# A change to a kernel

A Trainium2 kernel in raw Bass. Each change is traced through the code before it is run; then its result is given, and at the end why.

## The inputs

From the reference program:

~~~python
D_MODEL = 1024
BATCH = 1
SEQ = 1024
DEPTH = 1
GRID_W = 64
CTX_LEN = 256
N_BRANCH = 4
CONF_D = 512
CONF_K = 31
SSD_D = 768
SSD_HEADS = 12
SSD_HEAD_DIM = 64
SSD_GROUPS = 4
SSD_HPG = SSD_HEADS // SSD_GROUPS
SSD_STATE = 128
SSD_CONV_K = 3
SSD_CHUNK = 128
SSD_BC = SSD_GROUPS * SSD_STATE
SSD_XBC = SSD_D + 2 * SSD_BC
SSD_PROJ = SSD_D + SSD_XBC + 2 * SSD_HEADS
HY_D = 512
HY_ORDER = 2
HY_SHORT_K = 3
HY_EMB = 33
HY_BANDS = (HY_EMB - 1) // 2
HY_HID = 64
HY_N_FILT = HY_ORDER * 2 * HY_D
HY_MIN_DECAY = math.log(1e-2) / 1.5
HY_MAX_DECAY = math.log(1e-2) / 0.3
SC_D = 512
SC_K = 3
OFF_A = 0
OFF_B = OFF_A + 2 * CONF_D
OFF_C = OFF_B + SSD_PROJ
OFF_D = OFF_C + 3 * HY_D
OFF_G = OFF_D + 3 * SC_D
PROJ_TOTAL = OFF_G + N_BRANCH * D_MODEL
MOE_GROUPS = 4
MOE_EPG = 8
MOE_EXPERTS = MOE_GROUPS * MOE_EPG
MOE_TOP_K = 2
MOE_FF = 512
MOE_BLOCK = 128
DN_ALPHA = (2 * DEPTH) ** 0.25
DN_BETA = (8 * DEPTH) ** -0.25
LN_EPS = 1e-5
F32 = jnp.float32
~~~

The reference program's inputs, by name, type and shape:

~~~text
x: float32 [1, 1024, 1024]
c: float32 [1, 1024]
ctx: float32 [1, 256, 1024]
c_ctx: float32 [1024]
w_mod: float32 [1, 1024, 6144]
b_mod: float32 [1, 6144]
ln_g: float32 [1, 2, 1024]
ln_b: float32 [1, 2, 1024]
w_in: float32 [1, 1024, 10776]
conf_dw_w: float32 [1, 31, 512]
conf_dw_b: float32 [1, 512]
conf_ln_g: float32 [1, 512]
conf_ln_b: float32 [1, 512]
ssd_conv_w: float32 [1, 3, 1792]
ssd_conv_b: float32 [1, 1792]
ssd_a_log: float32 [1, 2, 12]
ssd_dt_bias: float32 [1, 2, 12]
ssd_d: float32 [1, 12]
ssd_norm_g: float32 [1, 768]
hy_short_w: float32 [1, 3, 1536]
hy_short_b: float32 [1, 1536]
hy_w1: float32 [1, 33, 64]
hy_b1: float32 [1, 64]
hy_w2: float32 [1, 64, 64]
hy_b2: float32 [1, 64]
hy_freq: float32 [1, 2, 64]
hy_w3: float32 [1, 64, 2048]
hy_bias: float32 [1, 2, 512]
sc_conv_w: float32 [1, 3, 512]
w_branch_a: float32 [1, 512, 1024]
w_branch_b: float32 [1, 768, 1024]
w_branch_c: float32 [1, 512, 1024]
w_branch_d: float32 [1, 512, 1024]
w_out: float32 [1, 1024, 1024]
rt_group_w: float32 [1, 1024, 4]
rt_group_b: float32 [1, 4]
rt_expert_w: float32 [1, 1024, 32]
rt_expert_b: float32 [1, 32]
ex_w_gate: float32 [1, 32, 1024, 512]
ex_w_up: float32 [1, 32, 1024, 512]
ex_w_down: float32 [1, 32, 512, 1024]
~~~

## The kernel

This version passes the check below. Parts that the changes do not touch are left out, as marked.

~~~python
import math
from dataclasses import dataclass
from contextlib import ExitStack, contextmanager
import numpy as np
import concourse.bass as bass
from concourse import mybir
F32 = mybir.dt.float32
F32R = mybir.dt.float32r
I32 = mybir.dt.int32
ALU = mybir.AluOpType
ACT = mybir.ActivationFunctionType
AX = mybir.AxisListType
P = 128
D = 1024
T = 1024
KT = D // P
TT = T // P
CTX = 256
# ... lines 19 to 21 left out
SSD_D = 768
HEADS = 12
GROUPS = 4
HPG = HEADS // GROUPS
HD = SSD_D // HEADS
CHUNKS = T // P
CTX_CHUNKS = CTX // P
SSD_CONV = (SSD_D + 2 * GROUPS * P) // P
HY_D = 512
HY_EMB = 33
# ... lines 32 to 36 left out
FF = 512
# ... lines 38 to 41 left out
RING = 4
# ... lines 43 to 49 left out
HY_ORDER = 2
# ... lines 51 to 60 left out
KEPT = 4
# ... lines 62 to 64 left out
    for step in CONV_STEPS:
# ... lines 66 to 69 left out
STEP_AT, CONV_ITEMS = step_items()
# ... lines 71 to 83 left out
COLS = {
# ... lines 85 to 103 left out
COL_AT, N_COLS = places(COLS)
# ... lines 105 to 146 left out
    for step in CONV_STEPS:
# ... lines 148 to 154 left out
    kt, n = w.shape[0] // P, w.shape[1] // P
# ... lines 156 to 162 left out
        self.eng, self.sem, self.start, self.steps = eng, sem, 0, 0
    def step(self, ins):
        ins.then_inc(self.sem, 1)
        self.steps += 1
        return ins
    def wait(self):
        self.eng.wait_ge(self.sem, self.start + self.steps)
    @contextmanager
    def turns(self, i, turns, per):
        before, steps = self.start, self.steps
# ... lines 173 to 176 left out
def item(array, n):
    return array[bass.ds(n, 1)].rearrange("o p n -> p (o n)")
# ... lines 179 to 181 left out
class Ring:
    def __init__(self, nc, ctx):
        self.nc = nc
        self.buf = ctx.enter_context(nc.sbuf_tensor("ring", [P, RING, KT * P], F32))
        self.rest = twin(nc, "ring", [P, RING, KT * P])
        self.landed = [ctx.enter_context(nc.semaphore(f"ring_landed{s}")) for s in range(RING)]
        self.freed = ctx.enter_context(nc.semaphore("ring_freed"))
        self.items = 0
# ... lines 190 to 196 left out
    def claim(self, n):
        base, self.items = self.items, self.items + n
        assert base % RING == 0 and n % RING == 0
        return base
# ... lines 201 to 203 left out
    def stream(self, sp):
        n = self.streamed
        self.streamed += 1
        base, count, source, regular = self.segments[n]
# ... lines 208 to 226 left out
        if n + 1 < len(self.segments):
            base, count, source, _ = self.segments[n + 1]
# ... lines 229 to 232 left out
    def done(self, item):
        return item + RING + 1
class Kernel:
    def __init__(self, nc, a, ctx):
        self.nc, self.a = nc, a
        self.ring = Ring(nc, ctx)
        sb = self.resident(ctx)
        self.uT = sb("uT", [P, KT, T])
        self.uT_rest = twin(nc, "uT", [P, KT, T])
        self.spare = sb("spare", [P, KT, T])
        self.uT_upper = twin(nc, "uT_upper", [P, KT, T])
        self.cols = sb("cols", [P, N_COLS])
# ... lines 245 to 249 left out
        self.ps = ctx.enter_context(nc.psum_tensor("ps", [P, 8, 512], F32))
    def resident(self, ctx):
        return lambda name, shape, dt=F32: ctx.enter_context(self.nc.sbuf_tensor(f"sb_{name}", shape, dt))
# ... lines 253 to 255 left out
    def const(self, name, i=0, n=None):
        at, end = CONST_AT[name]
        return self.consts[:, at + i:end if n is None else at + i + n]
# ... lines 259 to 262 left out
    def stage(self, name):
        nc, sems = self.nc, []
        with ExitStack() as ctx:
            def sb(n, shape, dt=F32):
                return ctx.enter_context(nc.sbuf_tensor(f"{name}_{n}", shape, dt))
            def sem(n):
                s = nc.alloc_semaphore(f"{name}_{n}")
                sems.append(s)
                return s
# ... lines 272 to 274 left out
    def split_product(self, slot, upper, x_rest, x_upper, out, cols, kt=KT, ready=None):
        lo, hi = cols
        for k in range(kt):
            weights = slice(k * P, (k + 1) * P)
            if ready is not None:
                ready(k)
            w = upper[:, slot % upper.shape[1], weights]
            parts = ((w, x_upper), (w, x_rest), (self.ring.rest[:, slot, weights], x_upper))
            for n, (weight, x) in enumerate(parts):
                last = self.nc.tensor.matmul(out, weight, x[:, k, lo:hi], start=(k == 0 and n == 0),
                                             stop=(k == kt - 1 and n == 2))
        return last
# ... lines 287 to 290 left out
    def product(self, slot, rhs, out, cols, kt=KT):
# ... lines 292 to 295 left out
def stage_front(k, q_tok, scratch, base_at):
    nc, a, ring, ps = k.nc, k.a, k.ring, k.ps
    kilo = 1024
    HM, COLS = HY_D // P, 32
# ... lines 300 to 306 left out
    with k.stage("front") as (sb, sem):
# ... lines 308 to 313 left out
        arg, whole, hid = at("arg", 88, [P, T // 2]), at("whole", 90, [P, T // 2]), at("hid", 92, [P, 2, T // 2])
# ... lines 315 to 317 left out
        featT, bias = at("featT", 112, [HY_EMB, T]), at("bias", 116, [1, HY_ORDER, HY_D])
# ... lines 319 to 321 left out
        upper = at("upper", 104, [P, 2, KT * P], F32R)
# ... lines 323 to 327 left out
        line = flat[:, 0:spot].rearrange("p (b t) -> p b t", b=2)
# ... lines 329 to 344 left out
        cast, w_split, blank, lined, hy_dve, convolved, shaped_ready, turned_mm, turned_ready = (sem(x) for x in (
# ... lines 346 to 351 left out
        def store(eng, n, done):
            kt, comp, o = units[n]
            eng.wait_ge(spec_ready, 2 * n + 2)
            for h in range(CH_HALVES):
                eng.dma_start(a["spectra"][(o * CH_HALVES + h) * KTILES + kt, :, comp, :, :],
                              spec[:, n % 2, :, h * HALF_C:(h + 1) * HALF_C]).then_inc(done, 16)
# ... lines 358 to 361 left out
        def sums_done(eng, n):
            if n % HY_ORDER:
                eng.wait_ge(ring.freed, ring.done(dft_base + n))
            else:
                eng.wait_ge(sums_mm, n // HY_ORDER + 1)
        def banks(m):
            return 2 * (m % 2)
        with nc.Block() as block:
            @block.sync
            def _(sp):
# ... lines 372 to 382 left out
                sp.dma_start(k.uT[:, :, :], a["xT"].rearrange("(k p) t -> p k t", p=P)).then_inc(x_in, 16)
# ... lines 384 to 388 left out
            def _(pe):
                def modulation(m):
# ... lines 391 to 399 left out
                    mm.then_inc(ring.freed, 1)
# ... lines 401 to 440 left out
                def project(m):
                    pe.wait_ge(w_split, m + 1)
# ... lines 443 to 449 left out
                    mm.then_inc(ring.freed, 1)
# ... lines 451 to 491 left out
                for n in range(len(units)):
# ... lines 493 to 510 left out
                    if last:
                        mm.then_inc(ring.freed, 1)
# ... lines 513 to 515 left out
                    block_sum(n, 1, slot + 1, 0, (2, 3, 6, 7)).then_inc(ring.freed if last else sums_mm, 1)
# ... lines 517 to 522 left out
            def _(act):
# ... lines 524 to 530 left out
                def modulated_rows(two):
                    act.wait_ge(ring.freed, ring.done(mod_base + 2 * two + 1))
                    nc.scalar.copy(mod_rows[:, 2 * two * P:2 * (two + 1) * P],
                                   ps[:, 6, 0:2 * P]).then_inc(mod_read, 1)
                def decay(i):
                    if i >= 4:
                        act.wait_ge(filt_read, 4 * (i // 2) - 5 + i % 2)
                    nc.scalar.activation(window[:, i % 4, :], deltas[:, :], ACT.Exp,
                                         scale=k.const("t01", tiles[i], 1)).then_inc(window_ready, 1)
# ... lines 540 to 561 left out
                for n in range(len(units)):
# ... lines 563 to 566 left out
                    for kt in split_at(n):
# ... lines 568 to 572 left out
                        nc.scalar.copy(k.uT_upper[:, kt, :], k.uT[:, kt, :]).then_inc(u_cast, 1)
# ... lines 574 to 583 left out
                for m in range(n_hy):
                    act.wait_ge(ring.freed, ring.done(hy_base + m))
# ... lines 586 to 589 left out
                    nc.scalar.copy(line[:, m % 2, 1:T + 1],
                                   ps[:, banks(m):banks(m) + 2, :].rearrange("p b n -> p (b n)")).then_inc(lined, 1)
# ... lines 592 to 602 left out
                    nc.scalar.activation(shaped[:, m % 2, :], conv[:, m % 2, :], ACT.Identity,
                                         bias=offset, scale=scale).then_inc(shaped_ready, 1)
# ... lines 605 to 611 left out
            def _(v):
# ... lines 613 to 637 left out
                for n, (t, o) in enumerate(halves):
# ... lines 639 to 652 left out
                    else:
                        v.sem_inc(filt_ready, 1)
# ... lines 655 to 666 left out
                tt(bias[:, :, :], bias[:, :, :], ps[0:1, 4:6, :], ALU.mult).then_inc(norm_read, 1)
                v.wait_ge(norm_read, 2)
                tt(k.norm[:, 1, :], k.norm[:, 0, :], k.col("hy_short_b", 0, 2 * HM), ALU.mult).then_inc(norm_read, 1)
                tt(even[0:1, 0, :, :], even[0:1, 0, :, :], bias[:, :, :], ALU.add).then_inc(bias_added, 1)
                for n in range(len(units)):
# ... lines 672 to 681 left out
                    v.sem_inc(sums_read, 1)
# ... lines 683 to 690 left out
                nc.vector.memset(line, 0.0).then_inc(blank, 1)
# ... lines 692 to 706 left out
def host_arrays(x, c, ctx, c_ctx, w_mod, b_mod, ln_g, ln_b, w_in, conf_dw_w, conf_dw_b, conf_ln_g, conf_ln_b,
# ... lines 708 to 721 left out
    cols = np.zeros((P, N_COLS), np.float32)
# ... lines 723 to 764 left out
def split_weights(k, act, v, base, m, upper, cast, w_split):
    nc, ring = k.nc, k.ring
    slot = m % RING
    if act is not None:
        ring.arrived(act, base, m // RING, slot)
        if m >= upper.shape[1]:
            act.wait_ge(ring.freed, ring.done(base + m - upper.shape[1]))
        nc.scalar.copy(upper[:, m % upper.shape[1], :], ring.buf[:, slot, :]).then_inc(cast, 1)
    if v is not None:
        v.wait_ge(cast, m + 1)
        nc.vector.tensor_tensor(ring.rest[:, slot, :], ring.buf[:, slot, :],
                                upper[:, m % upper.shape[1], :].bitcast(F32), ALU.subtract).then_inc(w_split, 1)
def ssd_scan_stages(k, merged):
    with ExitStack() as ctx:
        sb = k.resident(ctx)
        n = CHUNKS + CTX_CHUNKS
        dt = {name: sb("dt_" + name, [P, n, 2, HEADS]) for name in
              ("exp_cum", "dt_to_end", "total", "bias")}
        stage_ssd(k, dt, merged)
def stage_ssd(k, dt, scratch):
    nc, a, ring, ps = k.nc, k.a, k.ring, k.ps
    half, PAIR = SSD_D // 2, 2 * P
    FIRST = 11
# ... lines 788 to 796 stand in the diff
    spot, views = 0, []
    for w in (width + 2, width, width):
        views.append(flat[:, spot:spot + 2 * w].rearrange("p (b t) -> p b t", b=2))
        spot += 2 * w
    line, conv, shaped = views
    with k.stage("ssd") as (sb, sem):
        sb("arena", [P, ARENA // 4])
        base_at = nc.sbuf_base - ARENA
        def at_byte(name, spot, shape, dt=F32):
            return placed(nc, f"ssd_{name}", shape, dt, base_at + spot)
        upper, shaped_z = at_byte("upper", 0, [P, 2, KT * P], F32R), at_byte("shaped_z", 8192, [P, 2, T])
        turned = at_byte("turned", 16384, [P, 2, n_all, P])
        late = 27168
        uc, uc_rest = at_byte("uc", late, [P, KT, CTX]), at_byte("uc_rest", late, [P, KT, CTX], F32R)
        uc_upper = at_byte("uc_upper", late + 8192, [P, KT, CTX], F32R)
        small_at = late + 16384
        bias, a_log = at_byte("bias", small_at, [P, H2]), at_byte("a_log", small_at + 96, [P, H2])
        tmp, neg = at_byte("tmp", small_at + 192, [P, n_all, H2]), at_byte("neg", small_at + 1152, [P, n_all, H2])
        step, log_decay, log_step, to_end, cum = (
            at_byte(x, small_at + 2112 + 960 * q, [P, n_all, 2, HEADS])
# ... lines 817 to 823 stand in the diff
            "cast", "w_split", "lined", "dve", "convolved", "shaped_ready", "turned_mm", "turned_ready"))
        raw_ready, raw_turned, abs_ready, exp_ready, ln_ready, rate_ready = (sem(x) for x in (
            "raw_ready", "raw_turned", "abs_ready", "exp_ready", "ln_ready", "rate_ready"))
# ... lines 827 to 831 left out
        def banks(m):
            return 3 * (m % 2)
# ... lines 834 to 846 left out
        def wide(row):
            return row[:, :].unsqueeze(1).broadcast_to([P, n_all, H2])
        def heads(v):
            return v[:, :, :, :].rearrange("p c d h -> p c (d h)")
        def chunks_of(v):
            return v.rearrange("p (c h) -> p c h", c=n_all)
        def store_z(eng, m, done):
            t, at = turn_no(m), (m - 1 - convs) * P
# ... lines 855 to 861 stand in the diff
        off, skip = at_byte("off", 18432, [P, SSD_D]), at_byte("skip", 21504, [P, SSD_D])
        xs, xend = at_byte("xs", late, [P, 2, SSD_D]), at_byte("xend", late + 6144, [P, 2, SSD_D])
        b_tok = at_byte("b_tok", late + 12288, [P, 2, GROUPS * P])
        rows = at_byte("rows", late + 16384, [P, 2, HEADS * P], F32R)
        b_chan, c_chan = (at_byte(x, late + 28672 + 4096 * q, [P, 2, GROUPS, P]) for q, x in enumerate(("b_chan", "c_chan")))
        eye, ones = at_byte("eye", late + 36864, [P, P], F32R), at_byte("ones", late + 37376, [P, P], F32R)
        never = at_byte("never", late + 37888, [P, 2, PAIR], F32R)
        state_b, d_row = at_byte("state_b", late + 39936, [P, 2, SSD_D]), at_byte("d_row", late + 46080, [P, HEADS])
# ... lines 870 to 906 left out
        def load_state(eng, b, c, landed):
            eng.dma_start(xs[:, b, :], a["xbc_tok"][c, :, 0:SSD_D]).then_inc(landed, 16)
            eng.dma_start(b_tok[:, b, :], a["xbc_tok"][c, :, SSD_D:SSD_D + GROUPS * P]).then_inc(landed, 16)
        def load_out(eng, n, landed):
            c = chunk(n)
            for q, dst in enumerate((b_chan, c_chan)):
                src = a["xbc_chan"][GROUPS * q:GROUPS * (q + 1), :, c * P:(c + 1) * P]
                eng.dma_start(dst[:, n % 2, :, :], src.rearrange("g p t -> p g t")).then_inc(landed, 16)
# ... lines 915 to 920 stand in the diff
                sp.dma_start(d_row[:, :], k.row("ssd_d")).then_inc(d_in, 16)
                ring.stream(sp)
                for m in range(items - 2, items):
                    store_z(sp, m, last_out)
                for n in range(1, CHUNKS):
# ... lines 926 to 934 left out
                    sp.wait_ge(chan_out[b], 16 * sum(q % 2 == b for q in range(7, convs + 1)))
                    sp.wait_ge(tok_out[b], 16 * len(turn_order[:-2][b::2]))
# ... lines 937 to 964 stand in the diff
                    for d, tri in enumerate(("upto", "from")):
                        nc.tensor.matmul(cum_at[d], k.const(tri), log_decay[:, :, d, :], start=True, stop=True)
                    nc.tensor.matmul(total_at, k.ones[:, :], heads(log_decay), start=True, stop=True).then_inc(cum_mm, 1)
                def turn_cumulative():
                    pe.wait_ge(turned_ready, reads_until(convs + 1))
                    for f in range(2):
                        mm = nc.tensor.transpose(ps[0:CUMS, 6, f * P:(f + 1) * P],
                                                 cum[:, f * CHUNKS // 2:(f + 1) * CHUNKS // 2, :, :].rearrange(
                                                     "p c d h -> p (c d h)"), k.const("ident"))
                    mm.then_inc(cum_turned, 1)
                def turn(m):
# ... lines 976 to 986 left out
                    if with_ctx(m):
                        for c in range(CTX_CHUNKS):
                            mm = nc.tensor.transpose(ps[:, banks(m) + 2, CTX + c * P:CTX + (c + 1) * P],
                                                     shaped[:, m % 2, ctx_at + c * P:ctx_at + (c + 1) * P],
                                                     k.const("ident"))
# ... lines 992 to 999 left out
                def early_state(m):
                    if m:
# ... lines 1002 to 1008 stand in the diff
                    if m == turning + 2:
                        turn_cumulative()
                    for e in early_at(m)[:1]:
                        early_state(e)
                    if m >= 2 and turns(m - 1):
# ... lines 1014 to 1021 stand in the diff
                    if 6 * n + u >= 3:
                        pe.wait_ge(grown, 6 * n + u - 2)
# ... lines 1024 to 1038 left out
                    nc.tensor.matmul(ps[:, 3 + q, 0:half], k.const("ident"), skip[:, q * half:(q + 1) * half],
                                     start=True, stop=False)
# ... lines 1041 to 1055 left out
                pe.wait_ge(turned_ready, reads_until(items - 1) + 2)
# ... lines 1057 to 1085 left out
            def _(act):
# ... lines 1087 to 1105 left out
                for m in range(2):
                    split_weights(k, act, None, base, m, upper, cast, w_split)
                act.wait_ge(uc_in, 16)
                for kt in range(KT):
                    nc.scalar.activation(uc[:, kt, :], uc[:, kt, :], ACT.Identity, bias=k.mod[:, kt, 1:2],
                                         scale=k.mod[:, 8 + kt, 1:2]).then_inc(uc_shaped, 1)
                act.wait_ge(uc_shaped, KT)
# ... lines 1113 to 1119 stand in the diff
                nc.scalar.activation(neg[:, :, :], neg[:, :, :], ACT.Ln, bias=1.0).then_inc(ln_ready, 1)
# ... lines 1121 to 1127 stand in the diff
                        if m >= 3:
                            act.wait_ge(convolved, m - 2)
                        else:
                            act.wait_ge(dve, 1)
                        ins = nc.scalar.copy(line[:, b, 1:T + 1], both)
                        if with_ctx(m):
# ... lines 1134 to 1140 stand in the diff
                            nc.scalar.activation(heads(to_end), heads(to_end), ACT.Exp).then_inc(act_done, 1)
                            nc.scalar.activation(heads(dt["exp_cum"]), heads(cum), ACT.Exp).then_inc(act_done, 1)
                        if m >= 2 and turns(m - 1):
# ... lines 1144 to 1147 left out
                        nc.scalar.activation(shaped[:, b, 0:size], conv[:, b, 0:size], ACT.Silu,
                                             bias=k.col("ssd_conv_b", m - 1)).then_inc(shaped_ready, 1)
                    else:
                        free_shaped(m)
                        nc.scalar.activation(shaped_z[:, b, :], both, ACT.Silu).then_inc(shaped_ready, 1)
# ... lines 1153 to 1159 stand in the diff
                        act.wait_ge(raw_turned, 1)
                        nc.scalar.copy(eye[:, :], k.const("ident")).then_inc(rounded, 1)
                        nc.scalar.copy(ones[:, :], k.ones[:, :]).then_inc(rounded, 1)
                nc.scalar.preload_act_table(ACT.Exp)
                evacuate_turned(items - 1)
                act.wait_ge(dt_ready, 1)
                def grow(n, u):
# ... lines 1167 to 1173 left out
                    for d in range(2):
                        for e in range(2):
# ... lines 1176 to 1178 left out
                            ins = nc.scalar.activation(dst, ps[:, SEG[(6 * n + u) % 3], at_col:at_col + P], ACT.Exp,
                                                       bias=at("bias", chunk(n), d, h, h + 1))
                    ins.then_inc(grown, 1)
                for n in range(CHUNKS):
                    for u in range(6):
                        grow(n, u)
            @block.vector
# ... lines 1186 to 1203 stand in the diff
                tt(neg[:, :, :], tmp[:, :, :], neg[:, :, :], ALU.min).then_inc(abs_ready, 1)
                v.wait_ge(rate_ready, 1)
                ch.step(nc.vector.tensor_scalar(a_log[:, :], a_log[:, :], -1.0, None, ALU.mult))
                ch.wait()
                v.wait_ge(ln_ready, 1)
                nc.vector.scalar_tensor_tensor(out=heads(step), in0=tmp[:, :, :], scalar=0.0,
                                               in1=neg[:, :, :], op0=ALU.max, op1=ALU.add).then_inc(step_ready, 1)
                v.wait_ge(step_ready, 1)
                tt(heads(log_decay), heads(step), wide(a_log), ALU.mult).then_inc(decay_ready, 1)
# ... lines 1213 to 1248 left out
                def prepare():
# ... lines 1250 to 1254 left out
                    for d, kept in enumerate(("upto", "from")):
                        nc.vector.tensor_scalar(never[:, d, :].rearrange("p (e t) -> p e t", e=2),
                                                k.const(kept).unsqueeze(1).broadcast_to([P, 2, P]), 1.0, BIG, ALU.subtract,
                                                ALU.mult).then_inc(rounded, 1)
                for m in range(1, items):
                    if is_conv(m):
                        convolve(m)
                    for e in early_at(m):
                        early_state(e)
# ... lines 1264 to 1270 stand in the diff
                            nc.vector.tensor_copy(cum[:, :, d, :], chunks_of(cum_at[d])).then_inc(cum_read, 1)
                        v.wait_ge(cum_read, 2)
                        tt(heads(to_end), chunks_of(total_at), heads(cum), ALU.subtract).then_inc(cum_read, 1)
                        v.wait_ge(log_step_ready, 1)
                        ch.step(tt(heads(dt["bias"]), heads(log_step), heads(cum), ALU.subtract))
# ... lines 1276 to 1281 left out
                    if m == 3:
# ... lines 1283 to 1286 left out
                        v.sem_inc(dt_ready, 1)
                v.sem_inc(state_done, 1)
# ... lines 1289 to 1298 left out
                def take_off(n, d, dst):
                    v.wait_ge(off_mm, 2 * n + d + 1)
                    grown_by = at("exp_cum", chunk(n), d).rearrange("p (b h) -> p b h", b=2).unsqueeze(3)
                    tt(dst.rearrange("p (b h e) -> p b h e", b=2, e=HD),
                       halves(5).rearrange("p b (h e) -> p b h e", e=HD),
                       grown_by.broadcast_to([P, 2, 6, HD]), ALU.mult).then_inc(off_read, 1)
# ... lines 1305 to 1330 left out
                v.wait_ge(y_done, CHUNKS)
# ... lines 1332 to 1405 left out
def merge_part(k, name, sem, upper, y_upper, gates, prod, yT, yT_rest, kt, merged, norm=None, late=None, kept=0):
    nc, ring, ps, a = k.nc, k.ring, k.ps, k.a
    first, gated_tiles = prod is None, KT - kept
    base = ring.claim(KT + gated_tiles)
    gate_ready, prod_ready = sem(f"{name}_gate_ready"), sem(f"{name}_prod_ready")
    y_split, w_split, dve = sem(f"{name}_y_split"), sem(f"{name}_w_split"), sem(f"{name}_dve")
# ... lines 1412 to 1418 left out
    if late is not None:
        late, piece = late
# ... lines 1421 to 1436 left out
    def pool_program(pool):
# ... lines 1438 to 1445 left out
        if late is not None:
            pool.wait_ge(late_zero, 1)
            lo, hi = ROW_AT["b_late"]
            pool.dma_start(late[0:1, :, :].rearrange("p q n -> p (q n)"), a["rows"][:, lo:hi]).then_inc(late_b, 16)
# ... lines 1450 to 1454 left out
    def tensor_program(pe, free):
# ... lines 1456 to 1465 left out
        for i in range(KT):
            if i < 2:
                free(pe, 2 * i)
            if has_gate(i):
                pe.wait_ge(w_split, item_no(i, 0) + 1)
# ... lines 1471 to 1477 left out
                mm.then_inc(ring.freed, 1)
            if norm is not None and i:
                turn(i - 1)
            pe.wait_ge(w_split, item_no(i, 1) + 1)
# ... lines 1482 to 1491 left out
            mm.then_inc(ring.freed, 1)
# ... lines 1493 to 1502 left out
    def scalar_program(act, taken):
# ... lines 1504 to 1510 left out
        for i in range(KT):
# ... lines 1512 to 1517 left out
            if has_gate(i):
                act.wait_ge(ring.freed, ring.done(base + item_no(i, 0)))
# ... lines 1520 to 1527 left out
    def split_items(v, i):
        ch = chain[0]
        for part in range(2):
# ... lines 1531 to 1535 left out
            if n >= RING:
                v.wait_ge(ring.freed, ring.done(base + n - RING))
            cols = slice(0, widths[part])
# ... lines 1539 to 1542 left out
    def vector_program(v, y_done, ahead):
        ch = chain[0]
        def gate_chunk(c):
# ... lines 1546 to 1548 left out
            nc.vector.tensor_tensor(gated[:, c % 2, :], y_tok[:, c, 0:SSD_D], z[:, :], ALU.mult).then_inc(gate_done, 1)
# ... lines 1550 to 1559 left out
        def merge(i):
            if has_gate(i):
                v.wait_ge(gate_ready, i + 1)
            else:
                v.wait_ge(kept_in[i % 2], 16 * ((i - gated_tiles) // 2 + 1))
            v.wait_ge(ring.freed, ring.done(base + item_no(i, 1)))
            mine = merged[:, i, :]
            nc.vector.tensor_tensor(mine if first else prod[:, :], gate_of(i), both(gate_bank(i) + 2),
                                    ALU.mult).then_inc(prod_ready, 1)
            v.wait_ge(prod_ready, i + 1)
            if not first:
                ch.step(nc.vector.tensor_tensor(mine, mine, prod[:, :], ALU.add))
                ch.wait()
        def late_modulation(i):
            for q in range(LATE):
# ... lines 1575 to 1579 left out
                nc.vector.scalar_tensor_tensor(out=late[:, q, :], in0=piece[q], scalar=k.ccs[:, i, 0:1],
                                               in1=late[:, q, :], op0=ALU.mult, op1=ALU.add).then_inc(late_done, 1)
# ... lines 1582 to 1586 left out
        if late is not None:
            nc.vector.memset(late[:, :, :], 0.0).then_inc(late_zero, 1)
# ... lines 1589 to 1610 left out
def stage_mixers(k, y_cT, y_cT_rest, merged):
# ... lines 1612 to 1616 left out
    with k.stage("mix") as (sb, sem):
# ... lines 1618 to 1623 left out
        upper = at("upper", 40, [P, RING, KT * P], F32R)
# ... lines 1625 to 1631 left out
        def merge(name, prod, gates, yT, yT_rest, kt, **more):
            return merge_part(k, name, sem, upper, y_upper, gates, prod, yT, yT_rest, kt, merged, **more)
# ... lines 1634 to 1679 left out
def stage_long_conv(k, q_tok, q_rest, y_cT, work, work_rest):
    nc, a, ring, ps = k.nc, k.a, k.ring, k.ps
    base = ring.claim(CONV_ITEMS)
# ... lines 1683 to 1687 left out
    with k.stage("lc") as (sb, sem):
# ... lines 1689 to 1693 left out
        cross, upper = sb("cross", [P, RADIX, HALF_C]), sb("upper", [P, 2, 2, HALF_C])
# ... lines 1695 to 1710 left out
        with nc.Block() as block:
# ... lines 1712 to 1715 left out
            def _(pool):
# ... lines 1717 to 1728 left out
                pool.wait_ge(gate_out, 16 * 2 * KEPT)
            @block.tensor
            def _(pe):
                def front(o, h, kt):
# ... lines 1733 to 1737 left out
                    for q, pair in enumerate(((2, 3), (0, 1))):
                        item = front_at[u] + q
# ... lines 1740 to 1750 left out
                        mm.then_inc(ring.freed, 1)
                def back(o, h, kt):
# ... lines 1753 to 1756 left out
                    for q, pair in enumerate(((0, 1), (2, 3))):
                        item = back_at[unit(o, h, kt)] + q
# ... lines 1759 to 1767 left out
                        mm.then_inc(ring.freed, 1)
                def gate_half(g, h):
# ... lines 1770 to 1777 left out
                    for kt in range(KT):
                        parts = ((upper, k.uT_upper), (upper, k.uT_rest), (rest, k.uT_upper))
                        for i, (weight, x) in enumerate(parts):
                            mm = nc.tensor.matmul(ps[:, GATE_BANK, :], weight[:, kt, :], x[:, kt, lo:hi],
                                                  start=(kt == 0 and i == 0), stop=(kt == KT - 1 and i == 2))
                            if h == 0 and kt == 0 and i == 0:
                                mm.then_inc(ring.freed, 1)
                    mm.then_inc(gate_mm, 1)
                def turn(m):
                    if m == 0:
                        pe.wait_ge(gate_read, 2 * KEPT)
# ... lines 1789 to 1912 left out
def conformer_part(k, sem, upper, y_aT, y_dT, room):
    nc, ring, ps = k.nc, k.ring, k.ps
# ... lines 1915 to 1917 left out
    conf_items, items = 2 * tiles, 5 * tiles
    base = ring.claim(conf_items)
    ring.claim(3 * tiles)
    sig, val, cg, line, conv = (room[x] for x in ("sig", "val", "cg", "line", "conv"))
    cast, w_split, sig_ready, val_ready, dve = (sem(x) for x in (
# ... lines 1923 to 1929 left out
    def banks(b):
        return ps[:, b:b + 2, :].rearrange("p b n -> p (b n)")
    def done(m):
        return ring.done(base + m)
# ... lines 1934 to 2006 left out
        ch = Chain(v, dve)
        tt = nc.vector.tensor_tensor
# ... lines 2009 to 2119 left out
        sem, count = ((cg_ready, tiles), (xv_read, tiles), (bg_read, tiles), (var_ready, 1))[q]
# ... lines 2121 to 2144 left out
        ch.step(stt(out=s, in0=s, scalar=self.mv[:, 0:1], in1=self.g, op0=ALU.subtract, op1=ALU.mult))
# ... lines 2146 to 2158 left out
        ch.step(stt(out=u, in0=s, scalar=self.mv[:, 0:1], in1=u_g, op0=ALU.subtract, op1=ALU.mult))
# ... lines 2160 to 2163 left out
        ch.step(stt(out=s, in0=s, scalar=self.mv[:, 0:1], in1=self.g, op0=ALU.subtract, op1=ALU.mult))
# ... lines 2165 to 2187 left out
def stage_experts(k, rows, weights, plan, merged, merged_rest, early_in):
    nc, a, ps = k.nc, k.a, k.ps
# ... lines 2190 to 2192 left out
    QF = FF // 2
    CH, SLOT_N, AHEAD = 6, 4, 16
    BATCH_N, QUARTERS = 4, 4
    with k.stage("ex") as (sb, sem):
# ... lines 2197 to 2231 left out
        own, miss, cand, before, top = (rt[n] for n in ("own", "miss", "cand", "before", "top"))
# ... lines 2233 to 2247 left out
        raw = (k.spare[:, :, :].rearrange(flat, b=2), u_raw, merged[:, :, :].rearrange(flat, b=2))
        rest = (k.uT_upper[:, :, :].rearrange(flat, b=2), u_rest, merged_rest[:, :, :].rearrange(flat, b=2))
        upper = [k.ring.rest[:, 2 * n:2 * n + 2, :].rearrange("p r n -> p (r n)") for n in range(2)]
# ... lines 2251 to 2256 left out
        w_cast, w_split, m_cast, m_split = sem("w_cast"), sem("w_split"), sem("m_cast"), sem("m_split")
# ... lines 2258 to 2269 left out
        cast, whole, used = sem("cast"), sem("whole"), sem("used")
# ... lines 2271 to 2307 left out
        with nc.Block() as block:
            @block.sync
            def _(sp):
# ... lines 2311 to 2331 left out
                sp.dma_start(k.uT[:, 6, :], k.row("ln_b2")).then_inc(early_in, 16)
# ... lines 2333 to 2389 left out
            def _(pe):
# ... lines 2391 to 2396 left out
                def project(t):
# ... lines 2398 to 2400 left out
                    for kt in range(KT):
                        if t == 0:
                            pe.wait_ge(w_split, kt + 1)
# ... lines 2404 to 2442 left out
                    return nc.tensor.matmul(where, k.const("before"), chosen[:, lo:hi, :].rearrange("p t e -> p (t e)"),
                                            start=False, stop=True)
# ... lines 2445 to 2455 left out
                pe.sem_inc(x_mm, 1)
                pe.sem_inc(used, AHEAD)
# ... lines 2458 to 2474 left out
                def body(i, b, j):
                    pe.wait_ge(x_ready, i + 1)
                    for h in range(2):
                        pe.wait_ge(whole, i * CH + (h + 1))
                        for q in range(KT // 2):
                            kt, cols = h * KT // 2 + q, slice(q * FF, (q + 1) * FF)
# ... lines 2481 to 2483 left out
                    for h, bank in enumerate((1, 7)):
                        pe.wait_ge(whole, i * CH + (2 + h + 1))
                        for kt in range(KT):
                            cols = slice(kt * QF, (kt + 1) * QF)
# ... lines 2488 to 2497 left out
                    for h in range(2):
                        pe.wait_ge(whole, i * CH + (4 + h + 1))
                        pe.wait_ge(hidc_ready, i * 2 + (h + 1))
                        for q in range(2):
                            f = 2 * h + q
                            for n in range(2):
                                cols = slice(q * D + n * 512, q * D + (n + 1) * 512)
# ... lines 2505 to 2520 left out
            def _(act):
                def mod_row(part):
                    act.wait_ge(rows_mm, part + 1)
                    nc.scalar.activation(rows[:, part, :], ps[:, 2 * part:2 * part + 2, :].rearrange("p b n -> p (b n)"),
                                         ACT.Identity, bias=1.0 if part == 2 else 0.0).then_inc(rows_ready, 1)
# ... lines 2526 to 2554 left out
                def cast_chunk(i, b, j, m):
                    act.wait_ge(w_in[m // 2][b], j * 16 + 16)
                    act.wait_ge(used, i * CH + (m + AHEAD - SLOT_N + 1))
                    nc.scalar.copy(slot(m, b), chunk(raw, m, b)).then_inc(cast, 1)
                def cast_first(m):
                    act.wait_ge(w_in[m // 2][0], 16)
                    nc.scalar.copy(slot(m, 0), chunk(raw, m, 0)).then_inc(cast, 1)
# ... lines 2562 to 2577 left out
                def body(i, b, j):
# ... lines 2579 to 2581 left out
                    if first:
                        act.sem_inc(y_ready, 1)
# ... lines 2584 to 2614 left out
            def _(v):
                ch = Chain(v, dve)
                def rest_w_out(kt):
                    v.wait_ge(w_cast, kt + 1)
                    nc.vector.tensor_tensor(w_lo[:, kt, :], w_out[:, kt, :], w_up[:, kt, :].bitcast(F32),
                                            ALU.subtract).then_inc(w_split, 1)
                def rest_merged(t):
                    v.wait_ge(m_cast, t + 1)
                    cols = slice(t * P, (t + 1) * P)
# ... lines 2624 to 2642 left out
                def rest_chunk(i, b, m):
                    v.wait_ge(cast, i * CH + (m + 1))
                    nc.vector.tensor_tensor(chunk(rest, m, b), chunk(raw, m, b), slot(m, b).bitcast(F32),
                                            ALU.subtract).then_inc(whole, 1)
# ... lines 2647 to 2650 left out
                def pick(lo, hi):
# ... lines 2652 to 2654 left out
                    def wide(w, width):
                        return w.unsqueeze(2).broadcast_to([P, n, width])
# ... lines 2657 to 2719 left out
                def wide(w, width):
                    return w.unsqueeze(2).broadcast_to([P, TT, width])
                tt(which, best[:, 1, :], best[:, 0, :], ALU.subtract).then_inc(d_ready, 1)
                tt(g_exp, logits[:, :, 0:G], wide(top, G), ALU.subtract).then_inc(g_exp_in, 1)
# ... lines 2724 to 2760 left out
                for q in range(QUARTERS):
                    mine = slice(q * 2 * TT // QUARTERS, (q + 1) * 2 * TT // QUARTERS)
                    size = [P, 2 * TT // QUARTERS, P]
                    tt(in_block[:, mine, :], iota[:, 0:P].unsqueeze(1).broadcast_to(size),
                       at_f[:, 0, mine].unsqueeze(2).broadcast_to(size), ALU.is_equal).then_inc(hot_ready, 1)
# ... lines 2766 to 2786 left out
                def multiply(i, h, bank):
                    v.wait_ge(g_ready, i + 1)
                    v.wait_ge(used, i * CH + (AHEAD + 3 + h))
                    cols = slice(h * QF, (h + 1) * QF)
                    nc.vector.tensor_tensor(hid[:, cols], act_g[:, cols], ps[:, bank, 0:QF], ALU.mult).then_inc(hid_ready, 1)
# ... lines 2792 to 2841 left out
def weight_segments(a):
    def whole(name, n):
        return name, n, lambda j, slot: item(a[name], j * RING + slot)
    def merge(branch, gate):
        def source(j, slot):
            if slot % 2 == 0:
                return item(a["w_gate"], j * 2 + (gate * KT + slot // 2))
            return item(a["w_br_" + branch], j * 2 + slot // 2)
        return "merge_" + branch, 2 * KT, source
    tables, gates = {}, {}
    for step, at in STEP_AT.items():
# ... lines 2853 to 2857 left out
    def conv_source(j, slot):
        m = j * RING + slot
        return item(a["w_gate"], 3 * KT - KEPT + gates[m]) if m in gates else item(a["conv"], tables[m])
    def merge_c(j, slot):
        m = j * RING + slot
        gated = KT - KEPT
# ... lines 2864 to 2871 stand in the diff
        if name not in a:
            a[name] = nc.dram_tensor(name, shape, F32).ap()
    with ExitStack() as ctx:
        k = Kernel(nc, a, ctx)
        k.ring.plan([(n, source, name not in ("conv", "merge_c")) for name, n, source in weight_segments(a)])
# ... lines 2877 to 2898 left out
~~~

## The check

Each version is built for the chip and then run in the instruction-level simulator with its race detector on. The run must end, and the outputs must be finite and agree with the reference within bounds. A version can fail by a data race, a semaphore race, a deadlock, NaN or inf, wrong values, a read of memory that it has not written, or a refusal by the build. The simulator fills memory that was never written with NaN and refuses most reads of bytes that still belong to an earlier tile. The race detector takes semaphore waits and drains, with what follows from them, as order. Queue order serves between TensorE's matmuls and transposes, except in the row-tile case below; on another engine it does not order a compute instruction's write after an earlier compute instruction's read, whatever the distance. It also counts as data races, when nothing orders them, two engines on one PSUM bank and 32-partition quadrant, reads included; two matmuls from different row tiles of one tiling mode into one bank and quadrant; and two Pool instructions in which different Q7 cores both read or both write the same 16 partitions, the cores being counted from each operand's start partition. A wait on an engine's compute instruction covers its earlier compute instructions. Most reads of SBUF or PSUM bytes last written under another tensor's name are refused, padding included.

## Change 1, to the kernel above

~~~diff
--- before.py
+++ after.py
@@ -788,9 +788,9 @@
     ARENA = 73344
     n_all = CHUNKS + CTX_CHUNKS
     H2, CUMS = 2 * HEADS, CHUNKS * HEADS
-    items = 1 + SSD_CONV + SSD_D // P
-    full = items + -items % RING
-    base = ring.claim(full)
+    items, COLS = 1 + SSD_CONV + SSD_D // P, 32
+    SPAN = T * COLS // P
+    base = ring.claim(items - 1)
     width, ctx_at = T + CTX + 2, T + 2
     turning, convs = 6 + GROUPS, SSD_CONV
     flat = scratch[:, :, :].rearrange("p k t -> p (k t)")
@@ -817,7 +817,9 @@
             for q, x in enumerate(("step", "log_decay", "log_step", "to_end", "cum")))
         cum_up = at_byte("cum_up", small_at + 6912, [CUMS, 2, P], F32R)
         cum_lo = at_byte("cum_lo", small_at + 7936, [CUMS, 2, P], F32R)
-        raw = at_byte("raw", late + 28672, [H2, n_all * P])
+        raw = at_byte("raw", late + 28672, [P, SPAN + P])
+        w_dt = at_byte("w_dt", late + 30208, [P, KT, COLS])
+        w_dt_in, dt_mm = sem("w_dt_in"), sem("dt_mm")
         uc_in, small_in, uc_shaped, uc_cast, uc_split = (sem(x) for x in (
             "uc_in", "small_in", "uc_shaped", "uc_cast", "uc_split"))
         cast, w_split, lined, dve, convolved, shaped_ready, turned_mm, turned_ready = (sem(x) for x in (
@@ -855,7 +857,9 @@
             eng.wait_ge(turned_ready, reads_until(m) + 2)
             eng.dma_start(a["z_tok"][:, :, at:at + P].rearrange("c p m -> p c m"),
                           turned[:, t % 2, 0:CHUNKS, :]).then_inc(done, 16)
-        raw_turned_at = ps[:, 6, 0:n_all * H2]
+        raw_turned_at = ps[:, 6, 0:SPAN].rearrange("p (c q j) -> p q c j", c=2, j=COLS)[:, :, :, 0:H2]
+        raw_ctx_at = ps[:, 6, SPAN:SPAN + P].rearrange("p (f c j) -> p f c j", f=2, j=COLS)[:, :, :, 0:H2]
+        u_parts, uc_parts = (k.spare, k.uT), (uc_upper.bitcast(F32), uc)
         cum_at = [ps[:, 7, d * n_all * HEADS:(d + 1) * n_all * HEADS] for d in range(2)]
         total_at = ps[:, 7, n_all * H2:2 * n_all * H2]
         grow_f, grow_b = at_byte("grow_f", 0, [P, 2, HEADS, P]), at_byte("grow_b", 12288, [P, HEADS, P])
@@ -915,6 +919,8 @@
         with nc.Block() as block:
             @block.sync
             def _(sp):
+                sp.dma_start(w_dt[:, :, :], a["w_ssd"][0].rearrange("p (k m) -> p k m", k=KT)[:, :, 0:COLS]
+                             ).then_inc(w_dt_in, 16)
                 sp.dma_start(uc[:, :, :], a["ctxT"].rearrange("(k p) t -> p k t", p=P)).then_inc(uc_in, 16)
                 sp.dma_start(bias[:, :], k.row("dt_bias")).then_inc(small_in, 16)
                 sp.dma_start(a_log[:, :], k.row("a_log")).then_inc(small_in, 16)
@@ -937,28 +943,46 @@
                 sp.wait_ge(last_out, 32)
             @block.tensor
             def _(pe):
+                def step_rows():
+                    pe.wait_ge(w_dt_in, 16)
+                    for kt in range(KT):
+                        for f, x in enumerate(u_parts):
+                            for q in range(P // COLS):
+                                mm = nc.tensor.matmul(ps[q * COLS:(q + 1) * COLS, 0, 0:SPAN], w_dt[:, kt, :],
+                                                      x[:, kt, q * SPAN:(q + 1) * SPAN], start=(kt == f == 0),
+                                                      stop=(kt == KT - 1 and f == 1))
+                    mm.then_inc(dt_mm, 1)
+                def step_rows_ctx():
+                    for kt in range(KT):
+                        for q in range(P // COLS):
+                            f, c = q // 2, q % 2
+                            mm = nc.tensor.matmul(ps[q * COLS:(q + 1) * COLS, 1, 0:P], w_dt[:, kt, :],
+                                                  uc_parts[f][:, kt, c * P:(c + 1) * P], start=(kt == 0),
+                                                  stop=(kt == KT - 1))
+                    mm.then_inc(dt_mm, 1)
                 def project(m):
-                    pe.wait_ge(w_split, m + 1)
+                    pe.wait_ge(w_split, m)
                     if m == 2:
                         pe.wait_ge(raw_ready, 2)
                     if m >= 3:
                         pe.wait_ge(lined, m - 2)
                     for h, cols in enumerate(HALVES):
-                        mm = k.split_product(m % RING, upper, k.uT_rest, k.uT_upper, ps[:, banks(m) + h, :], cols)
+                        mm = k.split_product((m - 1) % RING, upper, k.uT_rest, k.uT_upper, ps[:, banks(m) + h, :], cols)
                     if m == 2:
                         cumulative()
                     if with_ctx(m):
-                        if m == 0:
+                        if m == 1:
                             pe.wait_ge(uc_split, 1)
+                            step_rows_ctx()
                         if m >= 3 and turns(m - 2):
                             pe.wait_ge(turned_ready, reads_until(m - 2) + 3)
-                        mm = k.split_product(m % RING, upper, uc_rest, uc_upper, ps[:, banks(m) + 2, 0:CTX], (0, CTX))
+                        mm = k.split_product((m - 1) % RING, upper, uc_rest, uc_upper, ps[:, banks(m) + 2, 0:CTX], (0, CTX))
                     mm.then_inc(ring.freed, 1)
                 def turn_raw():
                     pe.wait_ge(raw_ready, 2)
-                    for c in range(n_all):
-                        mm = nc.tensor.transpose(ps[:, 6, c * H2:(c + 1) * H2], raw[:, c * P:(c + 1) * P],
-                                                 k.const("ident")[0:H2, 0:H2])
+                    for c in range(SPAN // P + 1):
+                        mm = nc.tensor.transpose(ps[:, 6, c * P:(c + 1) * P], raw[:, c * P:(c + 1) * P],
+                                                 k.const("ident"))
                     mm.then_inc(raw_turned, 1)
                 def cumulative():
                     pe.wait_ge(decay_ready, 1)
@@ -1002,7 +1026,8 @@
                         pe.wait_ge(state_read, 2 * m)
                     pe.wait_ge(in_early[m % 2], 32 * (m // 2 + 1))
                     chunk_state(m, m % 2, early_sum)
-                for m in range(items):
+                step_rows()
+                for m in range(1, items):
                     project(m)
                     if m == 1:
                         turn_raw()
@@ -1014,8 +1039,6 @@
                         turn(m - 1)
                     for e in early_at(m)[1:]:
                         early_state(e)
-                pe.wait_ge(ring.freed, ring.done(base + items - 1))
-                pe.sem_inc(ring.freed, full - items)
                 turn(items - 1)
                 def segments(n, u):
                     at_bank = SEG[(6 * n + u) % 3]
@@ -1113,7 +1136,6 @@
                 nc.scalar.copy(uc_upper[:, :, :], uc[:, :, :]).then_inc(uc_cast, 1)
                 act.wait_ge(small_in, 32)
                 nc.scalar.activation(a_log[:, :], a_log[:, :], ACT.Exp).then_inc(rate_ready, 1)
-                split_weights(k, act, None, base, 2, upper, cast, w_split)
                 act.wait_ge(abs_ready, 2)
                 nc.scalar.activation(neg[:, :, :], neg[:, :, :], ACT.Exp).then_inc(exp_ready, 1)
                 act.wait_ge(exp_ready, 1)
@@ -1121,7 +1143,7 @@
                 act.wait_ge(step_ready, 1)
                 nc.scalar.activation(heads(log_step), heads(step), ACT.Ln).then_inc(log_step_ready, 1)
                 for m in range(1, items):
-                    act.wait_ge(ring.freed, ring.done(base + m))
+                    act.wait_ge(ring.freed, ring.done(base + m - 1))
                     b0, b = banks(m), m % 2
                     both = ps[:, b0:b0 + 2, :].rearrange("p b n -> p (b n)")
                     if is_conv(m):
@@ -1134,7 +1156,7 @@
                             ins = nc.scalar.copy(line[:, b, ctx_at + 1:ctx_at + 1 + CTX], ps[:, b0 + 2, 0:CTX])
                         ins.then_inc(lined, 1)
                         if m + 2 < items:
-                            split_weights(k, act, None, base, m + 2, upper, cast, w_split)
+                            split_weights(k, act, None, base, m + 1, upper, cast, w_split)
                         if m == 2:
                             act.wait_ge(cum_read, 3)
                             nc.scalar.activation(tmp[:, :, :], chunks_of(total_at), ACT.Exp).then_inc(act_done, 1)
@@ -1153,7 +1175,7 @@
                         act.wait_ge(shaped_ready, m)
                         act.sem_inc(lined, 1)
                         if m + 2 < items:
-                            split_weights(k, act, None, base, m + 2, upper, cast, w_split)
+                            split_weights(k, act, None, base, m + 1, upper, cast, w_split)
                         if turns(m - 1):
                             evacuate_turned(m - 1)
                     if m == convs + 2:
@@ -1186,18 +1208,24 @@
             def _(v):
                 ch = Chain(v, dve)
                 tt = nc.vector.tensor_tensor
-                ch.step(nc.vector.memset(line, 0.0))
                 for m in range(2):
                     split_weights(k, None, v, base, m, upper, cast, w_split)
+                ch.step(nc.vector.memset(line, 0.0))
                 v.wait_ge(uc_cast, 1)
                 tt(uc_rest[:, :, :], uc[:, :, :], uc_upper[:, :, :].bitcast(F32), ALU.subtract).then_inc(uc_split, 1)
-                v.wait_ge(ring.freed, ring.done(base))
-                nc.vector.tensor_copy(raw[:, 0:T], ps[0:H2, 0:2, :].rearrange("p b n -> p (b n)")).then_inc(raw_ready, 1)
-                nc.vector.tensor_copy(raw[:, T:T + CTX], ps[0:H2, 2, 0:CTX]).then_inc(raw_ready, 1)
-                split_weights(k, None, v, base, 2, upper, cast, w_split)
+                for part, at_raw in enumerate((slice(0, SPAN), slice(SPAN, SPAN + P))):
+                    v.wait_ge(dt_mm, part + 1)
+                    nc.vector.tensor_copy(raw[:, at_raw], ps[:, part, 0:at_raw.stop - at_raw.start]).then_inc(raw_ready, 1)
                 v.wait_ge(small_in, 32)
                 v.wait_ge(raw_turned, 1)
-                ch.step(tt(tmp[:, :, :], chunks_of(raw_turned_at), wide(bias), ALU.add))
+                ch.step(tt(tmp[:, 0:CHUNKS, :].rearrange("p (q c) j -> p q c j", c=2), raw_turned_at,
+                           bias[:, :].unsqueeze(1).unsqueeze(1).broadcast_to([P, CHUNKS // 2, 2, H2]), ALU.add))
+                ch.step(nc.vector.tensor_copy(tmp[:, CHUNKS:, :], raw_ctx_at[:, 1, :, :]))
+                ch.wait()
+                ch.step(tt(tmp[:, CHUNKS:, :], tmp[:, CHUNKS:, :], raw_ctx_at[:, 0, :, :], ALU.add))
+                ch.wait()
+                ch.step(tt(tmp[:, CHUNKS:, :], tmp[:, CHUNKS:, :],
+                           bias[:, :].unsqueeze(1).broadcast_to([P, CTX_CHUNKS, H2]), ALU.add))
                 ch.wait()
                 nc.vector.tensor_scalar(neg[:, :, :], tmp[:, :, :], -1.0, None, ALU.mult).then_inc(abs_ready, 1)
                 v.wait_ge(abs_ready, 1)
@@ -1264,7 +1292,7 @@
                     if m == convs + 2:
                         prepare()
                     if m + 2 < items:
-                        split_weights(k, None, v, base, m + 2, upper, cast, w_split)
+                        split_weights(k, None, v, base, m + 1, upper, cast, w_split)
                     if m == 1:
                         v.wait_ge(cum_mm, 1)
                         for d in range(2):
@@ -2864,8 +2892,10 @@
         if m >= 2 * gated:
             return item(a["w_br_c"], m - gated)
         return item(a["w_br_c"], m // 2) if m % 2 else item(a["w_gate"], 2 * KT + m // 2)
+    def ssd_source(j, slot):
+        return item(a["w_ssd"], j * RING + (slot + 1))
     return [whole("w_mod", EARLY), whole("dft", UNITS), whole("w_hy", 3 * HY_D // P), ("conv", CONV_ITEMS, conv_source),
-            whole("w_ssd", 1 + SSD_CONV + SSD_D // P), ("merge_c", 2 * KT - KEPT, merge_c), merge("b", 1),
+            ("w_ssd", SSD_CONV + SSD_D // P, ssd_source), ("merge_c", 2 * KT - KEPT, merge_c), merge("b", 1),
             whole("w_conf", 2 * CONF_D // P), whole("w_sc", 3 * SC_D // P), merge("a", 0), merge("d", 3)]
 def build_program(nc, a):
     for name, shape in SCRATCH.items():
~~~

### Trace

1. Hunks in order.
 - Constants: `COLS = 32`, `SPAN = T * COLS // P`, claim `items - 1`, `full` gone.
 - Buffers: `raw` becomes [P, SPAN + P]; new `w_dt` at late+30208; new semaphores `w_dt_in`, `dt_mm`.
 - Views: `raw_turned_at` and `raw_ctx_at` in bank 6; `u_parts = (k.spare, k.uT)`, `uc_parts = (uc_upper.bitcast(F32), uc)`.
 - Sync: one DMA into `w_dt`.
 - Tensor: `step_rows` (bank 0), `step_rows_ctx` (bank 1), shifted `project`, full-width `turn_raw`, loop from 1, `sem_inc(ring.freed, full - items)` removed.
 - Scalar: early split of item 2 removed, indices shifted by one.
 - Vector: memset moved, evacuation from banks 0 and 1, new sums into `tmp`, shifted splits.
 - Source: `ssd_source` skips item 0, count 20.

2. Ring count. SSD_CONV = (768 + 1024)/128 = 14, so items = 1 + 14 + 6 = 21 and the claim is 20, a multiple of RING. The tensor loop m = 1..20 frees once per `project`, 20 in all. The removed increment of 3 only padded 21 to 24. `ssd_source` gives item j*4 + slot + 1, 1 to 20. The counts agree.

3. Is each weight split before use? `project(1)` waits `w_split` 1 and uses slot 0, `upper` slot 0. `project(2)` waits 2, slot 1. Both are split up front. Scalar at m = 1 waits `ring.done(base)`, then splits index 2, for which `split_weights` itself waits `ring.done(base + 0)`; `project(3)` needs `w_split` 3. At m = 18, index 19 is split for `project(20)`, slot 19 % 4 = 3, and m = 19 fails `m + 2 < items`. The shift is uniform.

4. Is there a cycle around m = 1 and 2? The tensor queue runs step_rows, project 1 (waits `uc_split`), turn_raw (waits `raw_ready` 2), then project 2 with `cumulative` (waits `decay_ready`). Vector reaches `uc_split` after two splits, the memset and `uc_cast`, none dependent on turn_raw. It then takes `dt_mm` 1 and 2, both produced before turn_raw. Scalar goes through abs, exp, ln and log_step, which need only turn_raw's result and vector. Its m = 1 copy waits `dve` 1, the memset. No cycle is visible.

5. PSUM banks. step_rows writes bank 0 in four 32-partition column positions: w_dt[:, kt, :] is [128, 32], so each output is one quadrant and every matmul has the same full-height row tile. `start=(kt == f == 0)` is true once per quadrant, and clears bits only there. step_rows_ctx writes bank 1 likewise. Project 1 uses banks 3, 4, 5. Project 2 returns to banks 0 to 2, and waits `raw_ready` 2, after vector's two copies. While vector copies bank 0, the tensor engine may write bank 1, a different bank. The layout closes this.

6. Indexing of step values. SPAN = 256. Quadrant q holds tokens q*256 to q*256+255. Transposing 128-column piece c gives bank 6 columns c*128 + q*32 + j, and `(c q j) -> q c j` maps to chunk 2q + c, which `tmp`'s `(q c)` expects. Piece 2 gives f*64 + c*32 + j, matching `(f c j)`. Columns 0:24 are taken. Each vector instruction has at most one PSUM input, within the PSUM rule of the Trainium skill (page "PSUM — Partial Sum Buffer"); the two context parts are added through `tmp` with `ch.wait()` between. Arithmetic holds.

7. Space and legality. raw takes 384*4 = 1536 bytes, ending at late+30208 where w_dt starts; w_dt takes 1024, ending at late+31232. Old raw reached late+33792, so the footprint shrinks. The small block ends at late+16384+8960. `w_dt` is written by its own DMA under its own name, and the tensor engine waits `w_dt_in` 16. fp32 weights meet fp32 moving operands in step_rows. `uc_upper.bitcast(F32)` is called on the tensor, where the printed code bitcasts sliced patterns; whether that builds is not visible.

8. Who last wrote the bytes step_rows reads, and under which name? `x` is `k.spare`, then `k.uT`. The constructor allocates `self.uT = sb("uT", ...)` followed by `self.uT_rest = twin(nc, "uT", ...)`, and `self.spare = sb("spare", ...)` followed by `self.uT_upper = twin(nc, "uT_upper", ...)`. Each twin overlays the tensor just allocated: the experts stage uses `k.spare` as raw and `k.uT_upper` as rest, and the new sum spare + uT is meaningful only if spare holds the upper part and uT the remainder. The front stage writes `nc.scalar.copy(k.uT_upper[:, kt, :], k.uT[:, kt, :])`, so spare's bytes were last written as uT_upper. The body of `twin` and the line writing uT_rest are left out, but product readers use `k.uT_rest`.

9. Could something between rewrite spare under its own name? The long convolution's `gate_half` still reads `k.uT_upper` and `k.uT_rest`, and `project` here reads both again in the same stage. A rewrite as `spare` would break those reads by the same rule. So at step_rows the first matmul reads `k.spare[:, 0, 0:256]`, bytes last written under uT_upper. The check refuses most reads of bytes last written under another tensor's name.

10. The same question for the context. `tt(uc_rest[:, :, :], uc[:, :, :], ...)` overwrites the bytes at `late`, and `uc_rest` and `uc` are two separate `at_byte` tensors there. step_rows_ctx comes after `uc_split` 1, and for f = 1 reads `uc`, last written as `uc_rest`. This one rests on printed lines, but for the body of `placed`, which `at_byte` calls. The other half, `uc_upper.bitcast(F32)`, keeps the writer's name, and the split weights are likewise read through `.bitcast(F32)` of the written tensor. Two of the reads follow that form in reverse.

11. Later reuse: b_chan overlaps raw and w_dt, but its loads belong to the output phase, well after step_rows_ctx, as raw's reuse did before; the deciding waits are left out. It would in any case come after the reads in steps 9 and 10.

12. Weighing. Ring, splits, banks and index maps agree. The aliased reads are certain on every schedule: `k.spare` and `k.uT` at the first matmuls of step_rows, then `uc` in step_rows_ctx. Data values would be right, so the forecast is a refused read of bytes that belong to another tensor, met at the start of the ssd stage. The remaining doubt is whether `twin` shares a name with its base; it does not cover `uc` against `uc_rest`.

Verdict before the run: it reads memory that it has not written, or goes out of bounds (chance of passing: 17 in 100).

### Result

The version read memory that it had not written, or went out of bounds.

~~~text
RuntimeError: Attempt to read data for sbuf tensor sb_spare (id: 10) accessed memory that's potentially conflicting with
  - uT_upper_rest_51 (line 181, 
~~~

## Trying a fix

Step 8 found it: `sb_spare` (id 10) is `k.spare`, and `uT_upper_rest_51` is its twin, `k.uT_upper`; the text is cut after line 181. Step 10 covers `uc`. All four parts need their writers' names, with `bitcast(F32)` on the slices, as `split_weights` reads `upper`.

~~~diff
--- before.py
+++ after.py
@@ -860,5 +860,5 @@
         raw_turned_at = ps[:, 6, 0:SPAN].rearrange("p (c q j) -> p q c j", c=2, j=COLS)[:, :, :, 0:H2]
         raw_ctx_at = ps[:, 6, SPAN:SPAN + P].rearrange("p (f c j) -> p f c j", f=2, j=COLS)[:, :, :, 0:H2]
-        u_parts, uc_parts = (k.spare, k.uT), (uc_upper.bitcast(F32), uc)
+        u_parts, uc_parts = (k.uT_upper, k.uT_rest), (uc_upper, uc_rest)
         cum_at = [ps[:, 7, d * n_all * HEADS:(d + 1) * n_all * HEADS] for d in range(2)]
         total_at = ps[:, 7, n_all * H2:2 * n_all * H2]
@@ -950,5 +950,5 @@
                             for q in range(P // COLS):
                                 mm = nc.tensor.matmul(ps[q * COLS:(q + 1) * COLS, 0, 0:SPAN], w_dt[:, kt, :],
-                                                      x[:, kt, q * SPAN:(q + 1) * SPAN], start=(kt == f == 0),
+                                                      x[:, kt, q * SPAN:(q + 1) * SPAN].bitcast(F32), start=(kt == f == 0),
                                                       stop=(kt == KT - 1 and f == 1))
                     mm.then_inc(dt_mm, 1)
@@ -958,5 +958,5 @@
                             f, c = q // 2, q % 2
                             mm = nc.tensor.matmul(ps[q * COLS:(q + 1) * COLS, 1, 0:P], w_dt[:, kt, :],
-                                                  uc_parts[f][:, kt, c * P:(c + 1) * P], start=(kt == 0),
+                                                  uc_parts[f][:, kt, c * P:(c + 1) * P].bitcast(F32), start=(kt == 0),
                                                   stop=(kt == KT - 1))
                     mm.then_inc(dt_mm, 1)
~~~

The moving operands keep their addresses and fp32 format but now carry the names last written; `project` reads the same tensors, and `uc_split` still precedes the context reads. No byte, bank or count changes. The doubt is a second fault hidden behind the first read, in the four column positions of `step_rows` or the new sums into `tmp`. The trace found both consistent, so passing is likely. Chance of passing: 85 in 100.

The patched version passed the check.

The run confirms that reads through the writers' names are accepted and the values agree; the patched version was not run on a chip. The patch only quiets the check: addresses and bytes are unchanged, so the program does the same. It gives up no overlap and no part of the change. "All four parts need their writers' names" is false of `uc_upper.bitcast(F32)`, which had it. No run tested the `uT_rest` and `uc_rest` reads alone.

## Why change 1 failed

The rule, stated in the check section, is that most reads of SBUF or PSUM bytes last written under another tensor's name are refused. The new `step_rows` reads `k.spare`, whose bytes were last written as `k.uT_upper`. Before the change, `project` read the upper and remainder parts only through `k.uT_upper` and `k.uT_rest`, and those of the context through `uc_upper` and `uc_rest`.

The addresses and bytes stay the same, so by the code a chip would likely read the same upper and remainder values. Only the checker objects. The chip itself was not run.

The trace in hindsight. The cause and the place were right: steps 8 and 9 decided it.

Step 8 leaned on the left-out body of `twin` and on the unseen write of `uT_rest`; the message confirms the overlap for `uT_upper`, under a name of its own, and leaves `uT_rest` unshown. Step 7's doubt whether `uc_upper.bitcast(F32)` builds is settled: the failing version was built and reached the simulator. Step 11 left the waits before `b_chan` open as unseen; the patched version passed with them as they were.

Step 10's second fault, `uc` read after `uc_rest` was written, was not reached in the failing run; the patched version does not have it, since it reads `uc_rest`. The step's closing "Two of the reads" is one short: three of the four parts, `k.spare`, `k.uT` and `uc`, were read under a name other than the writer's, as step 12 lists.

To carry over. When a change adds a read of an overlaid buffer, find which name last wrote those bytes and read through that name, with a bitcast if another dtype is wanted, or have the bytes written again under the name that is read. Equal addresses and correct values do not satisfy this check.
